# A change to a kernel

A Trainium2 kernel in raw Bass. Each change is traced through the code before it is run; then its result is given, and at the end why.

## The inputs

From the reference program:

~~~python
D_MODEL = 1024
BATCH = 1
SEQ = 512
DEPTH = 2
DEC_BATCH = 1
DEC_SEQ = 64
PAST_LEN = 256
CHUNK = 64
Q_BLOCK = 128
N_HEADS = 8
Q_LORA = 256
KV_LORA = 128
NOPE_DIM = 64
ROPE_DIM = 32
V_DIM = 64
QK_DIM = NOPE_DIM + ROPE_DIM
ATTN_W = N_HEADS * V_DIM
POOL_W = D_MODEL - ATTN_W
POOL_WINDOWS = (2, 4, 8, 16)
POOL_GROUPS = len(POOL_WINDOWS)
POOL_GC = POOL_W // POOL_GROUPS
POOL_HIST = max(POOL_WINDOWS) - 1
IN_W = Q_LORA + KV_LORA + ROPE_DIM + POOL_W
MIX_W = ATTN_W + POOL_W
D_FF = 128 * ((8 * D_MODEL // 3 + 127) // 128)
N_EXPERTS = 8
TOP_K = 2
D_EXPERT = D_FF // 2
N_DENSE = (DEPTH + 1) // 2
N_MOE = DEPTH // 2
ROPE_THETA = 10000.0
EPS = 1e-6
ATTN_SCALE = QK_DIM ** -0.5
NEG_INF = -1e30
kernel_name = 'hymba_mla_pool_stream_step'
~~~

The reference program's inputs, by name, type and shape:

~~~text
x_prompt: float32 [1, 512, 1024]
x_sample: float32 [1, 64, 1024]
c_prompt: float32 [1, 1024]
c_sample: float32 [1, 1024]
cache_ckv: float32 [2, 1, 256, 128]
cache_krope: float32 [2, 1, 256, 32]
state_pool: float32 [2, 1, 15, 512]
g_mix: float32 [2, 1024]
g_ffn: float32 [2, 1024]
w_ada: float32 [2, 1024, 6144]
b_ada: float32 [2, 6144]
w_in: float32 [2, 1024, 928]
g_q_lat: float32 [2, 256]
g_kv_lat: float32 [2, 128]
w_uq: float32 [2, 256, 768]
w_ukv: float32 [2, 128, 1024]
g_qn_nope: float32 [2, 64]
g_qn_rope: float32 [2, 32]
g_kn_nope: float32 [2, 64]
g_kn_rope: float32 [2, 32]
w_pool: float32 [2, 4, 128, 128]
pool_scale: float32 [2, 512]
w_out: float32 [2, 1024, 1024]
w_ffn_gate: float32 [1, 1024, 2816]
w_ffn_up: float32 [1, 1024, 2816]
w_ffn_down: float32 [1, 2816, 1024]
w_router: float32 [1, 1024, 8]
b_router: float32 [1, 8]
w_exp_gate: float32 [1, 8, 1024, 1408]
w_exp_up: float32 [1, 8, 1024, 1408]
w_exp_down: float32 [1, 8, 1408, 1024]
~~~

## The kernel

This version passes the check below. Parts that the changes do not touch are left out, as marked.

~~~python
import math
from contextlib import ExitStack
import concourse.bass as bass
from concourse import mybir
ALU = mybir.AluOpType
ACT = mybir.ActivationFunctionType
F32 = mybir.dt.float32
U32 = mybir.dt.uint32
F32R = mybir.dt.float32r
AX = mybir.AxisListType
P = 128
D = 1024
KD = D // P
T_P, T_S = 512, 64
T = T_P + T_S
HALF = T // 2
DEPTH = 2
# ... lines 18 to 21 left out
NOPE, ROPE, VD = 64, 32, 64
# ... lines 23 to 31 left out
GRP_T = 3
# ... lines 33 to 35 left out
MOE_SLOTS = 6
MOE_SLOT = 2048
# ... lines 38 to 46 left out
TILES = [(t * P, min(P, T - t * P)) for t in range((T + P - 1) // P)]
KEYS = T_P + PAST + T_S
KTILES = [(t * P, min(P, KEYS - t * P)) for t in range((KEYS + P - 1) // P)]
NT, NKT = len(TILES), len(KTILES)
EXT = HIST + T_P + HIST + T_S
S_AT = HIST + T_P
SLOTS = 5
SLOT = 2 * KF * P
# ... lines 55 to 114 left out
def build(nc, d, o):
    with ExitStack() as ctx:
        def sb(name, shape, dt=F32):
            return ctx.enter_context(nc.sbuf_tensor(name, shape, dt))
        def sem(name):
            return ctx.enter_context(nc.semaphore(name))
        PS = ctx.enter_context(nc.psum_tensor("PS", [P, 8, 512], F32))
        big = sb("big", [P, SLOTS * SLOT + KD * T])
# ... lines 123 to 130 left out
        mod = sb("mod", [P, DEPTH, 48, 2])
        amod = sb("amod", [P, DEPTH, 2, KD, 2])
        ident = sb("ident", [P, P])
# ... lines 134 to 142 left out
        cs, ptab, glat, pscale, iota8, before, econst, tok_id, iota, grow, br = [packed(name) for name, _ in PACK[:-1]]
# ... lines 144 to 149 left out
        tw = sb("tw", [P, NT, 4])
# ... lines 151 to 157 left out
        slot_tok = sb("slot_tok", [P, N_LIST * GRP_T], U32)
        group_tok = sb("group_tok", [P, GRP_T], U32)
        tabf = sb("tabf", [P, 16])
# ... lines 161 to 165 left out
        zeros = sb("zeros", [P, D // 8])
# ... lines 167 to 173 left out
        found0 = work[:, V_END:V_END + GRP_T * NT * P].rearrange("p (g t n) -> p g t n", g=GRP_T, t=NT)
# ... lines 175 to 197 left out
        bada = msb("bada", [P, DEPTH, 48])
# ... lines 199 to 212 left out
        dw_hi, dw_lo = dsb("dw_hi", [P, 2, D]), dsb("dw_lo", [P, 2, D])
        mid_hi, mid_lo = dsb("mid_hi", [P, KF, T]), dsb("mid_lo", [P, KF, T])
        dw3_hi, dw3_lo = [v[:, KF - 2:KF, :].rearrange("p k t -> p (k t)")[:, 0:D] for v in (mid_hi, mid_lo)]
# ... lines 216 to 218 left out
        w_hi = sb("w_hi", [P, 3, MOE_SLOT], F32R)
        w_lo = sb("w_lo", [P, 3, MOE_SLOT], F32R)
        hg_hi = sb("hg_hi", [P, KD, GRP], F32R)
        hg_lo = sb("hg_lo", [P, KD, GRP], F32R)
        mt_hi = sb("mt_hi", [P, KF, GRP], F32R)
        mt_lo = sb("mt_lo", [P, KF, GRP], F32R)
        expert_ring = big[:, 0:MOE_SLOTS * MOE_SLOT].rearrange("p (s n) -> p s n", s=MOE_SLOTS)
        rest = big[:, MOE_SLOTS * MOE_SLOT:]
        mg = rest[:, 0:GRP_T * D].rearrange("p (b t n) -> p b t n", b=2, t=GRP_T)
# ... lines 228 to 236 stand in the diff
        past_in = sem("past_in")
        out_sem = sem("stored")
        slot_full = [sem(f"slot_full{i}") for i in range(SLOTS)]
        expert_full = [sem(f"expert_full{i}") for i in range(MOE_SLOTS)]
        setup = sem("setup")
        gains_set = sem("gains_set")
        silu_c = sem("silu_c")
        ada_done, row_done, modT_done, mod_done, amod_done = sem("ada_done"), sem("row_done"), sem("modT_done"), sem("mod_done"), sem("amod_done")
        lat_in, mod_in = [sem("lat_in0"), sem("lat_in1")], sem("mod_in")
        c_in, c_cleared, wpool_in = sem("c_in"), sem("c_cleared"), sem("wpool_in")
        tab_done = sem("tab_done")
        squared, ssum_done, ms_done, rms_done, hn_done = sem("squared"), sem("ssum_done"), sem("ms_done"), sem("rms_done"), sem("hn_done")
        rinv_done, rb_done = sem("rinv_done"), sem("rb_done")
        h_prompt, h_sample = sem("h_prompt"), sem("h_sample")
        z_done, z_stat, zn_done, lat_T, lat_done = sem("z_done"), sem("z_stat"), sem("zn_done"), sem("lat_T"), sem("lat_done")
        kr_done = sem("kr_done")
        u_done, u_copied, win_done, d_done, pool_done, pool_copied = (
            sem("u_done"), sem("u_copied"), sem("win_done"), sem("d_done"), sem("pool_done"), sem("pool_copied"))
        qk_done, qk_sq, qk_sum, qk_rms, qk_norm, krc_done, qk_T, qk_copied = (
            sem("qk_done"), sem("qk_sq"), sem("qk_sum"), sem("qk_rms"), sem("qk_norm"), sem("krc_done"), sem("qk_T"), sem("qk_copied"))
        v_copied = sem("v_copied")
        s_done, max_done, exp_done, rsum_done, pT_done, pT_copied, pv_done, o_copied = (
            sem("s_done"), sem("max_done"), sem("exp_done"), sem("rsum_done"), sem("pT_done"), sem("pT_copied"), sem("pv_done"), sem("o_copied"))
        mask_in = sem("mask_in")
        y_done, x_done = sem("y_done"), sem("x_done")
        silu_done, mid_done, acc_done = (
            sem("silu_done"), sem("mid_done"), sem("acc_done"))
        h_split_hi, h_split_lo, dw_split_hi, dw_split_lo, mid_split_hi, mid_split_lo, dense_unit = (
            sem("h_split_hi"), sem("h_split_lo"), sem("dw_split_hi"), sem("dw_split_lo"), sem("mid_split_hi"), sem("mid_split_lo"),
            sem("dense_unit"))
        lg_done, top_done, tw_done, picked_done, rank_done, pos_done, tab_ready = (
            sem("lg_done"), sem("top_done"), sem("tw_done"), sem("picked_done"), sem("rank_done"), sem("pos_done"), sem("tab_ready"))
        rows_T, rows_copied, rows_stored, scattered, list_in = (
            sem("rows_T"), sem("rows_copied"), sem("rows_stored"), sem("scattered"), sem("list_in"))
        wr_in, lg_copied, found0_done, list0_done, tok0_done = (
            sem("wr_in"), sem("lg_copied"), sem("found0_done"), sem("list0_done"), sem("tok0_done"))
        zero_set, y_cleared, first_in = sem("zero_set"), sem("y_cleared"), [sem(f"first_in{t}") for t in range(GRP_T)]
        gathered, gtok_done, g_T, g_hi, g_lo = sem("gathered"), sem("gtok_done"), sem("g_T"), sem("g_hi"), sem("g_lo")
        hi_done, lo_done, unit_done = sem("hi_done"), sem("lo_done"), sem("unit_done")
# ... lines 276 to 281 stand in the diff
        y_dst = nc.dram_tensor("y_slots", ((N_LIST - 1) * GRP, D), F32, kind="Internal").ap()
        list_dst = nc.dram_tensor("slot_list", (N_LIST * GRP, 1), U32, kind="Internal").ap()
        def dense_buffers(g):
            return (dw3_hi, dw3_lo) if g == 2 else (dw_hi[:, g % 2, :], dw_lo[:, g % 2, :])
        def dense_half(u):
            if u < 2 * KF:
                return u // 2, u % 2 * D, D
# ... lines 289 to 297 left out
        class Chain:
            def __init__(self, eng, s):
                self.eng, self.s, self.n = eng, s, 0
            def step(self, ins):
                ins.then_inc(self.s, 1)
                self.n += 1
# ... lines 304 to 306 left out
        def _(sp):
# ... lines 308 to 326 left out
            def fill_ada(n):
                fill("ada", n, d["ada"][n // ADA_PARTS, n % ADA_PARTS], 2 * D)
            def fill_projections(l):
# ... lines 330 to 332 left out
                fill("u0", l, d["w_u"][l, 0], 2 * D)
                fill("u1", l, d["w_u"][l, 1], 2 * D)
# ... lines 335 to 346 left out
            sp.dma_start(ident[:], d["ident"]).then_inc(c_in, 16)
# ... lines 348 to 366 left out
            for n in range(2 * ADA_PARTS + 2, ADA_JOBS * ADA_PARTS):
# ... lines 368 to 370 left out
                if n == FIRST_A + 4:
                    store_caches(0)
                    fill("o0", 0, d["w_o"][0, 0], 2 * D)
            for j in range(1, 4):
                fill(f"o{j}", 0, d["w_o"][0, j], 2 * D)
            for e in range(N_DENSE_PARTS):
                for c in range(EXP_N):
                    fill("dense", e * EXP_N + c, d["w_gu"][e, c] if c < KF else d["w_dn"][e, c - KF], 2 * D if c < KF else SLOT)
# ... lines 379 to 390 left out
            for j in range(4):
                fill(f"o{j}", 1, d["w_o"][1, j], 2 * D)
            sp.wait_ge(zero_set, 2)
            sp.dma_start(y_dst.rearrange("(p g) (h n) -> p (g h) n", p=P, h=8),
                         zeros[:].unsqueeze(1).to_broadcast([P, 8 * (N_LIST - 1) * GRP_T, D // 8])).then_inc(y_cleared, 16)
# ... lines 396 to 406 left out
            for u in range(MOE_SLOTS):
                if u == 4:
                    for t, (at, n) in enumerate(TILES):
# ... lines 410 to 412 left out
                    sp.wait_ge(first_in[GRP_T - 1], 16)
                for s_ in range(u * MOE_SLOT // SLOT, ((u + 1) * MOE_SLOT - 1) // SLOT + 1):
# ... lines 415 to 426 left out
            for j in range(MAX_OVER):
                with sp.If(n_over > j):
                    e = sp.value_load(tab[0:1, 10 + j:11 + j], min_val=0, max_val=N_EXP - 1)
                    for u in range(UNITS_G):
                        expert_unit(e, u, (N_EXP + j) * UNITS_G + u - MOE_SLOTS + 1)
            for u in range(2):
# ... lines 433 to 438 stand in the diff
        def _(pe):
            def have(kind, n):
                pe.wait_ge(slot_full[SLOT_OF[kind, n]], 16 * FILL_OF[kind, n])
                return SLOT_OF[kind, n]
            def keep_clock(bank, count):
                for _ in range(count):
                    pe.matmul(PS[:, bank, 0:P], ident[:], ident[:], start=True, stop=True)
            def rms_sum(n):
# ... lines 447 to 449 left out
                if n == 2:
                    pe.wait_ge(acc_done, KD * N_DENSE_PARTS - 2)
                    keep_clock(0, 10)
                elif n:
                    pe.wait_ge(x_done, KD * (n // 2) + KD - 2)
                    keep_clock(4, 10)
# ... lines 456 to 459 left out
                if n:
                    keep_clock(0 if n == 2 else 4, 2)
            def rms_spread(n):
                pe.wait_ge(rinv_done, n + 1)
                for t in range(NORM_N):
                    at = t % 3 * NORM_T
                    mm = pe.matmul(PS[:, RMS_BANK[n] + t // 3, at:at + NORM_T], rms[:, 1, t:t + 1].to_broadcast([NORM_T, P]), ident[0:NORM_T, 0:NORM_T],
                                   start=True, stop=True)
                mm.then_inc(rb_done, 1)
                if n:
                    keep_clock(0 if n == 2 else 4, 6)
            def ada_turn(job):
                pe.wait_ge(row_done, job + 1)
                for b in range(2):
                    mm = pe.transpose(PS[:, 7, (2 + b) * P:(3 + b) * P], modrow[:, b * P:(b + 1) * P], ident[:])
                mm.then_inc(modT_done, 1)
            def ada_chunk(n):
# ... lines 477 to 480 left out
                for q in range(2):
                    k = 2 * part + q
                    for j in range(4):
                        at = q * D + j * ADA_W
# ... lines 485 to 494 left out
            def mixer(l):
                def latents(t):
                    at, n = TILES[t]
# ... lines 498 to 513 left out
                def latents_turn(t):
                    at, n = TILES[t]
# ... lines 516 to 713 left out
            def turn_rows():
# ... lines 715 to 732 left out
                for k in range(KD):
                    pe.wait_ge(h_prompt, KD * (2 * DEPTH - 1) + k + 1)
                    pe.wait_ge(h_sample, KD * (2 * DEPTH - 1) + k + 1)
# ... lines 736 to 752 left out
                for g in range(GRP_T):
                    list_tile(g)
                pe.wait_ge(rows_copied, NT)
                keep_clock(4, 24)
            def turn_first(t):
# ... lines 758 to 760 left out
                for k in range(KD):
                    mm = pe.matmul(PS[:, FIRST_BANK[t] + k // 4, (k % 4) * P:(k % 4 + 1) * P], hg[:, t, k * P:(k + 1) * P], ident[:],
                                   start=True, stop=True)
                mm.then_inc(g_T, 1)
            def turn_group(i, t):
                pe.wait_ge(gathered, i * 16 * GRP_T)
                pe.wait_ge(g_lo, i * GRP_T + t)
                for k in range(KD):
                    mm = pe.transpose(PS[:, 6 + k // 4, (k % 4) * P:(k % 4 + 1) * P], hg[:, t, k * P:(k + 1) * P], ident[:])
                mm.then_inc(g_T, 1)
            def group(i):
                n = pe.value_load(tab[0:1, bass.ds(i, 1)], min_val=1, max_val=GRP_T)
                def turn_pair(t, q):
                    for f in range(2 * q, min(2 * q + 2, KF)):
                        c, b = f // 4, f % 4
                        mm = pe.transpose(PS[:, 6 + f % 2, t * P:(t + 1) * P], mg[:, c % 2, t, b * P:(b + 1) * P], ident[:])
                    return mm
                for u, (w, c, j) in enumerate(EXPERT_UNITS):
                    if u in PAIR_AT:
                        q = PAIR_AT[u]
                        pe.wait_ge(gmid, i * 3 + q // 2 + 1)
                        pe.wait_ge(*((m_lo, i * N_TURNS + q) if q else (g_lo, (i + 1) * GRP_T)))
# ... lines 783 to 789 left out
                    if u == 2:
                        pe.wait_ge(g_lo, (i + 1) * GRP_T)
# ... lines 792 to 802 left out
                    def body(t):
                        if u == 0:
                            pe.wait_ge(g_lo, i * GRP_T + t + 1)
# ... lines 806 to 809 left out
                        for q in range(rows):
# ... lines 811 to 813 left out
                            for r, (x_, w_) in enumerate(((hi, W_hi), (hi, W_lo), (lo, W_hi))):
                                mm = pe.matmul(PS[:, first_bank + t, 0:cols], x_, w_, start=(k == 0 and r == 0), stop=(k == last and r == 2))
                        return mm
                    for t in range(GRP_T - 1, 0, -1):
# ... lines 818 to 820 left out
            def experts():
                turn_rows()
                for t in range(GRP_T):
                    turn_first(t)
                pe.wait_ge(tab_ready, 1)
                for q in range(N_EXP):
                    group(q)
                n_over = pe.value_load(tab[0:1, 12:13], min_val=0, max_val=MAX_OVER)
# ... lines 829 to 845 stand in the diff
            for n in range(2 * ADA_PARTS):
                if n == 2 * ADA_PARTS - 2:
                    rms_sum(0)
                if n == 2 * ADA_PARTS - 1:
                    rms_spread(0)
                ada_chunk(n)
                if n % ADA_PARTS == ADA_PARTS - 1:
                    ada_turn(n // ADA_PARTS)
            keep_clock(2, 8)
            for l in range(DEPTH):
# ... lines 856 to 866 left out
        def _(act):
# ... lines 868 to 886 left out
            def split_out(l, part):
# ... lines 888 to 895 left out
                at = (m % 2) * D + (1 - a) * 4 * P
# ... lines 897 to 914 left out
            def norm_root(n):
                act.wait_ge(ms_done, n + 1)
                act.activation(rms[:, 0, :], PS[0:NORM_T, RMS_BANK[n], 0:NORM_N], ACT.Sqrt, bias=eps[0:NORM_T, :], scale=1.0 / D).then_inc(rms_done, 1)
            def norm(n):
# ... lines 919 to 925 left out
                for k in range(KD):
                    act.wait_ge(hn_done, KD * n + k + 1)
                    act.activation(hT[:, k, 0:T_P], hT[:, k, 0:T_P], ACT.Identity, bias=mod[:, l, 24 * which + k, 0:1],
                                   scale=amod[:, l, which, k, 0:1]).then_inc(h_prompt, 1)
# ... lines 930 to 945 left out
            def mixer(l):
                for t, (at, n) in enumerate(TILES):
# ... lines 948 to 951 left out
                    for j, (c0, w) in enumerate(((0, Q_LORA), (Q_LORA, KV_LORA), (Q_LORA + KV_LORA, ROPE))):
                        chain.step(act.activation(sq[0:n, b, c0:c0 + w], PS[0:n, b, c0:c0 + w], ACT.Square,
                                                  scale=float(w) ** -0.5, accum_out=stat[0:n, b, j:j + 1]))
# ... lines 955 to 973 left out
                for j in range(QKT):
# ... lines 975 to 987 left out
                    act.activation(rst[0:n, j % 2, 8:16], stat[0:n, j % 2, 8:16], ACT.Sqrt, bias=eps[0:n, :],
                                   scale=1.0 / ROPE).then_inc(qk_rms, 1)
# ... lines 990 to 996 left out
                def pool_groups(i):
                    b, h = i // 2, i % 2
                    act.wait_ge(pool_done, 2 * POOL_G * l + i + 1)
                    act.activation(o_hi[:, 4 + b, h * HALF:(h + 1) * HALF], PS[:, POOL_BANK[i % 4], 0:HALF], ACT.Copy,
                                   scale=pscale[:, l, b:b + 1]).then_inc(pool_copied, 1)
# ... lines 1002 to 1027 left out
            def latents_out(l, t):
# ... lines 1029 to 1035 left out
                act.activation(ckvT[:, kat:kat + n], PS[:, 2 + t % 2, 2 * P:2 * P + n], ACT.Copy, scale=glat[:, l, 2:3]).then_inc(lat_done, 1)
            def heads_out(l, j):
                at, n = TILES[j] if j < NT else KTILES[j - NT]
                dst = (qT if j < NT else kT)[0:QK, :, at:at + n]
                for h in range(2):
                    act.wait_ge(qk_T, 2 * (QKT * l + j) + h + 1)
                    src = PS[0:QK, 4 + (2 * j + h) % 2, :].rearrange("p (b t) -> p b t", b=4)[:, :, 0:n]
                    act.activation(dst[:, 4 * h:4 * h + 4, :], src, ACT.Copy,
                                   scale=g96[:, l, (0 if j < NT else 1):(1 if j < NT else 2)]).then_inc(qk_copied, 1)
# ... lines 1045 to 1074 left out
            def turned_group(i, t, bank=6):
                act.wait_ge(g_T, i * GRP_T + t + 1)
                act.copy(hg_hi[:, :, t * P:(t + 1) * P], PS[:, bank:bank + 2, :].rearrange("p b (k t) -> p (b k) t", k=4)).then_inc(g_hi, 1)
            def group(i):
                n = act.value_load(tab[0:1, bass.ds(i, 1)], min_val=1, max_val=GRP_T)
                def wide(op, s, *after):
                    with act.If(n > 1):
                        for a in after:
                            act.wait_ge(*a)
                        op(GRP_T).then_inc(s, 1)
# ... lines 1085 to 1111 left out
            def experts():
                act.wait_ge(lg_done, 1)
                act.copy(rstd[0:N_EXP, 0:HALF], PS[0:N_EXP, 0, 0:HALF]).then_inc(lg_copied, 1)
                for t, (at, n) in enumerate(TILES):
# ... lines 1116 to 1119 left out
                act.activation(tw[:, :, 1:2], tw[:, :, 0:1], ACT.Exp).then_inc(top_done, 1)
                act.wait_ge(out_sem, 16 * 6 * DEPTH)
                act.wait_ge(y_done, KD * DEPTH)
                for u in range(2):
                    split_unit(0, u)
                for t in range(GRP_T):
                    turned_group(0, t, FIRST_BANK[t])
                act.wait_ge(tab_ready, 1)
                for q in range(N_EXP):
                    group(q)
                n_over = act.value_load(tab[0:1, 12:13], min_val=0, max_val=MAX_OVER)
# ... lines 1131 to 1136 stand in the diff
            act.wait_ge(setup, 1)
            squares(0)
            ada_rows(0)
            norm_root(0)
            ada_rows(1)
            for l in range(DEPTH):
# ... lines 1143 to 1150 left out
        def _(dve):
            chain = Chain(dve, dve_chain)
            def sum_squares(n, m):
                if m:
# ... lines 1155 to 1157 left out
                    dve.tensor_tensor(rstd[:], rstd[:], sqx[:, m % 2, :], ALU.add).then_inc(ssum_done, 1)
            def sum_squares_dense(e, m):
                if m:
# ... lines 1161 to 1163 left out
                    dve.tensor_tensor(rstd_d, rstd_d, sqx_d[:, m % 2, :], ALU.add).then_inc(ssum_done, 1)
# ... lines 1165 to 1174 left out
            def norm(n):
# ... lines 1176 to 1178 left out
                for k in range(KD):
                    dve.tensor_tensor(hT[:, k, :].rearrange("p (h t) -> p h t", h=2), x[:, k, :].rearrange("p (h t) -> p h t", h=2),
                                      PS[:, RMS_BANK[n]:RMS_BANK[n] + 2, 0:HALF], ALU.mult).then_inc(hn_done, 1)
# ... lines 1182 to 1188 left out
            def modulation(job):
                l, v = job // 6, job % 6
                dve.wait_ge(modT_done, job + 1)
                dve.tensor_tensor(mod[:, l, 8 * v:8 * v + 8, :].rearrange("p (j b) c -> p j b c", b=2),
                                  PS[:, 7, 2 * P:4 * P].rearrange("p (b j x) -> p j b x", b=2, j=4)[:, :, :, 0:2],
                                  bada[:, l, 8 * v:8 * v + 8].rearrange("p (j b) -> p j b", b=2).unsqueeze(3).to_broadcast([P, 4, 2, 2]),
                                  ALU.add).then_inc(mod_done, 1)
                if v % 3 == 1:
                    dve.wait_ge(mod_done, job + 1)
                    dve.scalar_tensor_tensor(out=amod[:, l, v // 3], in0=mod[:, l, 8 * v:8 * v + 8, :], scalar=1.0,
                                             in1=gmix[:, l, v // 3, :].unsqueeze(2).to_broadcast([P, KD, 2]),
                                             op0=ALU.add, op1=ALU.mult).then_inc(amod_done, 1)
# ... lines 1201 to 1205 left out
            def add_gated(bank, l, m, gate, last_sem):
                for h, c0, c1, a, cond in ((0, 0, HALF, 0, 0), (1, 0, T_P - HALF, HALF, 0), (1, T_P - HALF, HALF, T_P, 1)):
                    w = x[:, m, a:a + c1 - c0]
                    ins = dve.scalar_tensor_tensor(out=w, in0=PS[:, bank + h, c0:c1], scalar=mod[:, l, gate + m, cond:cond + 1],
                                                   in1=w, op0=ALU.mult, op1=ALU.add)
                ins.then_inc(last_sem, 1)
# ... lines 1212 to 1221 left out
            def mixer(l):
                for t, (at, n) in enumerate(TILES):
# ... lines 1224 to 1230 left out
                    dve.tensor_scalar(tok[0:n, b, Q_LORA:Q_LORA + KV_LORA], PS[0:n, b, Q_LORA:Q_LORA + KV_LORA], rst[0:n, b, 1:2],
                                      None, ALU.mult).then_inc(zn_done, 1)
# ... lines 1233 to 1242 left out
                def pool_diff(b):
# ... lines 1244 to 1250 left out
                    dve.scalar_tensor_tensor(out=dT[:, b, T_P:T], in0=s[:, S_AT + HIST:EXT], scalar=1.0 / w, in1=uE[:, b, S_AT + HIST:EXT],
                                             op0=ALU.mult, op1=ALU.subtract).then_inc(d_done, 1)
                for j in range(QKT):
# ... lines 1254 to 1258 left out
                    if j < NT:
                        heads = sq[0:n, b, :].rearrange("p (h c) -> p h c", h=NH)
                        chain.step(dve.tensor_reduce(stat[0:n, b, 0:8], heads[:, :, 0:NOPE], AX.X, ALU.add))
                        dve.tensor_reduce(stat[0:n, b, 8:16], heads[:, :, NOPE:QK], AX.X, ALU.add).then_inc(qk_sum, 1)
                    else:
                        heads = sq[0:n, b, 0:512].rearrange("p (h c) -> p h c", h=NH)
                        chain.step(dve.memset(stat[0:n, b, 8:16], 1.0))
                        dve.tensor_reduce(stat[0:n, b, 0:8], heads, AX.X, ALU.add).then_inc(qk_sum, 1)
# ... lines 1267 to 1279 left out
                    else:
                        r = rst[0:n, b, 0:8].unsqueeze(2).to_broadcast([n, NH, NOPE])
                        dve.tensor_tensor(rows[:, :, 0:NOPE], PS[0:n, b0, :].rearrange("p (h c) -> p h c", h=NH), r,
                                          ALU.mult).then_inc(qk_norm, 1)
# ... lines 1284 to 1316 left out
                def outputs_scale(i):
# ... lines 1318 to 1322 left out
                    dve.tensor_tensor(hT[:, 0:4, at:at + n], PS[:, O_BANK[i % 2], :].rearrange("p (b t) -> p b t", b=4)[:, :, 0:n],
                                      wide[:, :, 0:n], ALU.mult).then_inc(o_copied, 1)
# ... lines 1325 to 1330 left out
                def pool_lo(i):
# ... lines 1332 to 1334 left out
                    dve.scalar_tensor_tensor(out=o_lo[:, 4 + b, at], in0=PS[:, POOL_BANK[i % 4], 0:HALF], scalar=pscale[:, l, b:b + 1],
                                             in1=o_hi[:, 4 + b, at].bitcast(F32), op0=ALU.mult, op1=ALU.subtract).then_inc(o_lo_done, 1)
# ... lines 1337 to 1375 left out
            def route():
# ... lines 1377 to 1381 left out
                chain.step(dve.tensor_tensor(logit[:, 0:4, :], v[:, 0:4, :], brb, ALU.add))
                chain.step(dve.tensor_tensor(logit[0:T_S, 4, :], v[0:T_S, 4, :], br[0:T_S, :], ALU.add))
# ... lines 1384 to 1391 left out
                dve.tensor_tensor(tw[:, :, 0:1], top[:, :, 1:2], top[:, :, 0:1], ALU.subtract).then_inc(tw_done, 1)
# ... lines 1393 to 1397 left out
                chain.step(dve.tensor_tensor(picked[:, 0:NT, :], oh[:, 0], oh[:, 1], ALU.add))
# ... lines 1399 to 1403 left out
                chain.step(dve.scalar_tensor_tensor(out=place0[:], in0=rank[:, 0:NT, 0], scalar=1.0, in1=picked[:, 0:NT, 0], op0=ALU.add, op1=ALU.mult))
# ... lines 1405 to 1408 left out
                for g in range(GRP_T):
                    dve.scalar_tensor_tensor(out=found0[:, g], in0=place0[:].unsqueeze(2).to_broadcast([P, NT, P]), scalar=-float(g * P),
                                             in1=iota[:].unsqueeze(1).to_broadcast([P, NT, P]), op0=ALU.add, op1=ALU.is_equal).then_inc(found0_done, 1)
                for g in range(GRP_T):
# ... lines 1413 to 1417 left out
                big = over[:, 2, :]
                chain.step(dve.memset(over[:, 4, 0:1], 0.0))
                for e in range(1, N_EXP):
                    chain.sync()
                    chain.step(dve.tensor_tensor(over[:, 4, e:e + 1], over[:, 4, e - 1:e], big[:, e - 1:e], ALU.add))
                chain.sync()
                chain.step(dve.tensor_tensor(over[:, 5, :], over[:, 4, :], econst[:, 2, :], ALU.add))
                chain.sync()
                chain.step(dve.tensor_scalar(over[:, 5, :], over[:, 5, :], float(GRP), None, ALU.mult))
                chain.step(dve.tensor_scalar(pos_e[:, 0], rank[:, 0:NT, :], float(GRP), None, ALU.is_ge))
                chain.step(dve.tensor_tensor(pos_e[:, 1], rank[:, 0:NT, :], each(econst[:, 1, :]), ALU.add))
                chain.sync()
                chain.step(dve.tensor_tensor(pos_e[:, 0], pos_e[:, 0], each(over[:, 5, :]), ALU.mult))
                chain.sync()
                chain.step(dve.tensor_tensor(pos_e[:, 0], pos_e[:, 0], pos_e[:, 1], ALU.add))
                chain.sync()
                for k in range(2):
                    chain.step(dve.tensor_tensor(oh[:, k], oh[:, k], pos_e[:, 0], ALU.mult))
                chain.sync()
                for k in range(2):
                    chain.step(dve.tensor_reduce(pos_f[:, k, :], oh[:, k], AX.X, ALU.add))
                chain.sync()
                dve.tensor_copy(pos[:], pos_f[:]).then_inc(pos_done, 1)
                chain.step(dve.scalar_tensor_tensor(out=tabf[:, 0:N_EXP], in0=over[:, 0, :], scalar=1.0, in1=over[:, 1, :], op0=ALU.add, op1=ALU.add))
                chain.step(dve.tensor_reduce(tabf[:, 12:13], big, AX.X, ALU.add))
                for j in range(MAX_OVER):
                    chain.sync()
                    chain.step(dve.scalar_tensor_tensor(out=pos_e[:, 1, 0, :], in0=over[:, 4, :], scalar=float(j), in1=big, op0=ALU.is_equal, op1=ALU.mult))
                    chain.sync()
                    chain.step(dve.tensor_tensor(pos_e[:, 1, 1, :], pos_e[:, 1, 0, :], econst[:, 0, :], ALU.mult))
                    chain.step(dve.scalar_tensor_tensor(out=pos_e[:, 1, 2, :], in0=over[:, 3, :], scalar=1.0, in1=pos_e[:, 1, 0, :], op0=ALU.add, op1=ALU.mult))
                    chain.sync()
                    chain.step(dve.tensor_reduce(tabf[:, 10 + j:11 + j], pos_e[:, 1, 1, :], AX.X, ALU.add))
                    chain.step(dve.tensor_reduce(tabf[:, N_EXP + j:N_EXP + j + 1], pos_e[:, 1, 2, :], AX.X, ALU.add))
                chain.sync()
                chain.step(dve.tensor_scalar(tabf[:, 13:14], tabf[:, 12:13], float(N_EXP), None, ALU.add))
                chain.sync()
                dve.tensor_copy(tab[:, 0:14], tabf[:, 0:14]).then_inc(tab_ready, 1)
                dve.wait_ge(top_done, 1)
                chain.step(dve.tensor_scalar(tw[:, :, 2:3], tw[:, :, 1:2], 1.0, None, ALU.add))
# ... lines 1458 to 1464 stand in the diff
                w = UNIT_COLS[u]
                dve.tensor_tensor(w_lo[:, u % 3, 0:w], expert_ring[:, u % MOE_SLOTS, 0:w], w_hi[:, u % 3, 0:w].bitcast(F32),
                                  ALU.subtract).then_inc(lo_done, 1)
            def turned_group(i, t, bank=6):
                dve.wait_ge(g_hi, i * GRP_T + t + 1)
                dve.tensor_tensor(hg_lo[:, :, t * P:(t + 1) * P], PS[:, bank:bank + 2, :].rearrange("p b (k t) -> p (b k) t", k=4),
                                  hg_hi[:, :, t * P:(t + 1) * P].bitcast(F32), ALU.subtract).then_inc(g_lo, 1)
            def group(i):
                n = dve.value_load(tab[0:1, bass.ds(i, 1)], min_val=1, max_val=GRP_T)
                def wide(op, s, *after):
                    with dve.If(n > 1):
                        for a in after:
                            dve.wait_ge(*a)
                        op(GRP_T).then_inc(s, 1)
# ... lines 1479 to 1482 left out
                for u in range(UNITS_G):
                    if u in (4, 8, 12):
                        c = u // 4 - 1
                        part = mg[:, c % 2, :, 0:W_GU[c]]
                        wide(lambda q: dve.tensor_tensor(part[:, 0:q], part[:, 0:q], PS[:, 3:3 + q, 0:W_GU[c]], ALU.mult),
# ... lines 1488 to 1499 left out
            def experts():
# ... lines 1501 to 1503 left out
                dve.wait_ge(out_sem, 16 * 6 * DEPTH)
                dve.memset(tabf[:, 14:16], 0.0).then_inc(y_copied, 2)
                dve.wait_ge(tab_ready, 1)
                for t in range(GRP_T):
                    turned_group(0, t, FIRST_BANK[t])
                for q in range(N_EXP):
                    group(q)
                n_over = dve.value_load(tab[0:1, 12:13], min_val=0, max_val=MAX_OVER)
# ... lines 1512 to 1529 stand in the diff
                def finish(e, m):
                    dve.wait_ge(dense_unit, e * DENSE_UNITS + 2 * KF + 2 * m + 4)
                    add_gated(2 * (m % 4), l, m, 40, acc_done)
                    if m:
                        sum_squares_dense(e, m - 1)
                for e in range(N_DENSE_PARTS):
                    for u in range(DENSE_UNITS):
# ... lines 1537 to 1539 left out
                        if turned:
# ... lines 1541 to 1543 left out
                            dve.tensor_tensor(mid[:, c % 2, :].rearrange("p (h t) -> p h t", h=2), sg[:, c % 2, :].rearrange("p (h t) -> p h t", h=2),
                                              PS[:, b0 + 2:b0 + 4, 0:HALF], ALU.mult).then_inc(mid_done, 1)
# ... lines 1546 to 1569 left out
            for l in range(DEPTH):
                if l:
                    norm(2 * l)
                if l == 0:
# ... lines 1574 to 1576 left out
                    dve.tensor_scalar(g96[:, :, 0], g96[:, :, 0], SCALE, None, ALU.mult).then_inc(gains_set, 1)
# ... lines 1578 to 1581 left out
        def _(pool):
            chain = Chain(pool, pool_chain)
            def tables(l):
# ... lines 1585 to 1587 left out
                for j, tab in enumerate((qtab, ktab)):
                    for half, lo, hi in ((0, 0, ROPE), (1, 0, hr), (1, hr, ROPE)):
                        ga, gb = (lo, hi) if half == 0 else (hr - lo, hr - lo + hr)
                        pool.tensor_tensor(tab[:, half, :, lo:hi], cs[:, half, :, lo:hi],
                                           grow[:, l, j, ga:gb].unsqueeze(1).to_broadcast([P, NT, hi - lo]), ALU.mult).then_inc(tab_done, 1)
            def norm(n):
# ... lines 1594 to 1596 left out
                for k in range(KD):
                    pool.wait_ge(hn_done, KD * n + k + 1)
                    pool.tensor_scalar(hT[:, k, T_P:T], hT[:, k, T_P:T], amod[:, l, which, k, 1:2], mod[:, l, 24 * which + k, 1:2],
                                       ALU.mult, ALU.add).then_inc(h_sample, 1)
            def windows(l):
                pool.wait_ge(setup, l + 1)
                pool.wait_ge(past_in, 64 * (l + 1))
                for b in range(POOL_G):
# ... lines 1605 to 1608 left out
                    for i in range(b + 1):
# ... lines 1610 to 1612 left out
                        chain.step(pool.tensor_tensor(dst[:, lo:EXT], src[:, lo:EXT], src[:, lo - step:EXT - step], ALU.add))
                        chain.sync()
                        src = dst
                    pool.tensor_tensor(src[:, HIST:HIST + 16], src[:, HIST:HIST + 16], ptab[:, b, :], ALU.mult).then_inc(win_done, 1)
# ... lines 1617 to 1627 left out
            for l in range(DEPTH):
# ... lines 1629 to 1637 left out
            for t in range(GRP_T):
# ... lines 1639 to 1643 left out
            for k in range(2):
                for t, (at, n) in enumerate(TILES):
                    pool.indirect_dma_start(list_dst, bass.IndirectOffsetOnAxis(pos[0:n, k, t:t + 1], 0), tok_u[0:n, t:t + 1],
                                            None).then_inc(scattered, 16)
            def gather(i):
                pool.tensor_copy(group_tok[:], slot_tok[:, bass.ds(i * GRP_T, GRP_T)]).then_inc(gtok_done, 1)
                pool.wait_ge(gtok_done, i)
                n = pool.value_load(tab[0:1, bass.ds(i - 1, 1)], min_val=1, max_val=GRP_T)
                for t in range(GRP_T):
# ... lines 1653 to 1657 left out
            with pool.Fori(0, pool.value_load(tab[0:1, 13:14], min_val=N_EXP, max_val=N_EXP + MAX_OVER)) as i:
                pool.wait_ge(g_T, (i + 1) * GRP_T)
                n = gather(i + 1)
                dst = y_dst.rearrange("(g t p) n -> g p t n", t=GRP_T, p=P)[bass.ds(i, 1)].rearrange("a p t n -> (a p) t n")
# ... lines 1662 to 1667 left out
            groups = pool.value_load(tab[0:1, 13:14], min_val=N_EXP, max_val=N_EXP + MAX_OVER)
            pool.wait_ge(y_stored, (groups + 1) * 16)
            pool.value_load(tab[0:1, bass.ds(groups - 1, 1)], min_val=1, max_val=GRP_T)
            for t, (at, n) in enumerate(TILES):
                if t >= 4:
                    pool.wait_ge(back_T, t - 3)
# ... lines 1674 to 1679 stand in the diff
    pos = np.concatenate([np.arange(T_P), PAST + np.arange(T_S), np.zeros(NT * P - T)]).astype(np.float32)
    ang = (pos[:, None] * inv[None, :]).astype(np.float32).astype(np.float64)
    c, s = np.cos(ang), np.sin(ang)
    cs = np.stack([np.concatenate([c, c], 1), np.concatenate([-s, s], 1)]).astype(np.float32)
    cs = cs.reshape(2, NT, P, ROPE).transpose(2, 0, 1, 3)
    ptab = np.ones((P, POOL_G, 16), np.float32)
# ... lines 1686 to 1690 left out
    before = (p[:, None] < p[None, :]).astype(np.float32)
# ... lines 1692 to 1695 left out
    at = 2 * np.arange(MASKS)[:, None]
# ... lines 1697 to 1700 left out
    return {"chunk_mask": mask, "before": before, "econst": econst, "tok_id": tok_id, "tok_u": tok_id.astype(np.uint32),
            "iota": np.tile(p[None, :] + 1.0, (P, 1)).astype(np.float32),
            "ident": np.eye(P, dtype=np.float32), "cs": cs, "ptab": ptab, "iota8": iota8}
def kernel(**inp):
# ... lines 1705 to 1711 left out
    w_in = a["w_in"].reshape(DEPTH, KD, P, -1)
    w_lat = w_in[..., :LAT].transpose(0, 2, 1, 3)
    w_ukv = a["w_ukv"].reshape(DEPTH, KV_LORA, NH, NOPE + VD)
    w_ukv = np.concatenate([w_ukv[..., :NOPE].reshape(DEPTH, KV_LORA, -1), w_ukv[..., NOPE:].reshape(DEPTH, KV_LORA, -1)], -1)
    w_uq = a["w_uq"].reshape(DEPTH, 2, P, NH * QK).transpose(0, 2, 1, 3).reshape(DEPTH, P, -1)
    w_pool = a["w_pool"].transpose(0, 2, 1, 3).reshape(DEPTH, P, -1)
# ... lines 1718 to 1724 left out
    def expert_chunks(g, u, dn):
        gu = [w.reshape(N_EXP, 2, 4, P, F_EXP).transpose(0, 1, 3, 2, 4) for w in (g, u)]
        dn = dn.reshape(N_EXP, KF, P, D).transpose(0, 2, 1, 3)
# ... lines 1728 to 1735 left out
    def split(w):
        return w[0].reshape(D, N_DENSE_PARTS, F_EXP).transpose(1, 0, 2)
    arrays = {
        "x": x.T.reshape(KD, P, T).transpose(1, 0, 2),
        "c": c.T.reshape(KD, P, 2).transpose(1, 0, 2),
        "ada": a["w_ada"].reshape(DEPTH, ADA_PARTS, 2, P, 6, D).transpose(0, 4, 1, 3, 2, 5).reshape(ADA_JOBS, ADA_PARTS, P, -1),
# ... lines 1742 to 1744 left out
        "krope": a["cache_krope"].reshape(DEPTH, 2, P, ROPE),
        "ckv": a["cache_ckv"][:, 0].transpose(0, 2, 1),
        "hist": a["state_pool"][:, 0].reshape(DEPTH, HIST, POOL_G, P).transpose(0, 3, 2, 1),
        "w_t0": w_lat[:, :, 0:4].reshape(DEPTH, P, -1),
        "w_t1": w_lat[:, :, 4:8].reshape(DEPTH, P, -1),
# ... lines 1750 to 1754 left out
        "w_dn": out_blocks(a["w_ffn_down"][0].reshape(N_DENSE_PARTS, F_EXP, D), 2),
# ... lines 1756 to 1760 left out
    consts.update(glat=np.concatenate([cols(a["g_q_lat"]), cols(a["g_kv_lat"])], 1).transpose(2, 0, 1), g96=g96,
                  grow=np.tile(np.stack([a["g_qn_rope"], a["g_kn_rope"]], 1)[None], (P, 1, 1, 1)),
                  pscale=cols(a["pool_scale"]).transpose(2, 0, 1), br=np.tile(a["b_router"][0][None], (P, 1)))
# ... lines 1764 to 1779 left out
~~~

## The check

Each version is built for the chip and then run in the instruction-level simulator with its race detector on. The run must end, and the outputs must be finite and agree with the reference within bounds. A version can fail by a data race, a semaphore race, a deadlock, NaN or inf, wrong values, a read of memory that it has not written, or a refusal by the build. The simulator fills memory that was never written with NaN and refuses most reads of bytes that still belong to an earlier tile.

## Change 1, to the kernel above

~~~diff
--- before.py
+++ after.py
@@ -228,9 +228,8 @@
         yg = rest[:, 0:GRP_T * D].rearrange("p (t n) -> p t n", t=GRP_T)
         hg = rest[:, GRP_T * D:2 * GRP_T * D].rearrange("p (t n) -> p t n", t=GRP_T)
         h_rows = big[:, SLOTS * SLOT - NT * D:SLOTS * SLOT].rearrange("p (t n) -> p t n", t=NT)
-        back = big[:, 2 * MOE_SLOT:2 * MOE_SLOT + 2 * NT * P + 8 * D]
-        weigh = back[:, 0:2 * NT * P].rearrange("p (t k n) -> p t k n", t=NT, k=2)
-        found = back[:, 2 * NT * P:].rearrange("p (t k n) -> p t k n", t=4, k=2)
+        found = big[:, 2 * MOE_SLOT:2 * MOE_SLOT + 8 * D].rearrange("p (t k n) -> p t k n", t=4, k=2)
+        gated = rest[:, GRP_T * D:GRP_T * D + NT * 4 * P].rearrange("p (t k n) -> p t k n", t=NT, k=4)
         ow_hi_done, ow_lo_done, oh_done, o_hi_done, o_lo_done = (
             sem("ow_hi_done"), sem("ow_lo_done"), sem("oh_done"), sem("o_hi_done"), sem("o_lo_done"))
         const_in, x_in = sem("const_in"), sem("x_in")
@@ -276,6 +275,7 @@
         gsilu, gmid, m_T, m_hi, m_lo, y_copied, y_stored = (
             sem("gsilu"), sem("gmid"), sem("m_T"), sem("m_hi"), sem("m_lo"), sem("y_copied"), sem("y_stored"))
         back_in, weighed, back_T, added = [sem(f"back_in{t}") for t in range(NT)], sem("weighed"), sem("back_T"), sem("added")
+        weights_set, groups_done, combined, gate_done, half_added = sem("weights_set"), sem("groups_done"), sem("combined"), sem("gate_done"), sem("half_added")
         act_chain, dve_chain, pool_chain = sem("act_chain"), sem("dve_chain"), sem("pool_chain")
         PARTS = N_DENSE_PARTS
         row_dst = nc.dram_tensor("h_rows", (T, D), F32, kind="Internal").ap()
@@ -433,6 +433,7 @@
                 expert_unit(0, u, n_over * UNITS_G + N_EXP * UNITS_G + u - MOE_SLOTS + 1)
             for t, (at, n) in enumerate(TILES):
                 sp.wait_ge(added, t + 1)
+                sp.wait_ge(half_added, t + 1)
                 sp.dma_start(o["y"][:, :, at:at + n], x[:, :, at:at + n]).then_inc(out_sem, 16)
             sp.wait_ge(out_sem, 16 * (6 * DEPTH + NT))
         @block.tensor
@@ -829,17 +830,16 @@
                 with pe.If(n_over > 0):
                     with pe.Fori(0, n_over) as q:
                         group(q + N_EXP)
-                pe.wait_ge(weighed, 1)
-                keep_clock(6, 40)
-                pe.wait_ge(weighed, 2 * NT)
+                pe.wait_ge(groups_done, 1)
+                keep_clock(6, 90)
                 for t, (at, n) in enumerate(TILES):
-                    pe.wait_ge(back_in[t], 32)
+                    pe.wait_ge(combined, t + 1)
                     if t >= 4:
                         pe.wait_ge(added, t - 3)
+                        pe.wait_ge(gate_done, t - 3)
                     for k in range(KD):
-                        for j in range(2):
-                            mm = pe.matmul(PS[:, 2 * (t % 4) + k // 4, (k % 4) * P:(k % 4) * P + n], found[0:n, t % 4, j, k * P:(k + 1) * P],
-                                           weigh[0:n, t, j, 0:n], start=(j == 0), stop=(j == 1))
+                        mm = pe.transpose(PS[:, 2 * (t % 4) + k // 4, (k % 4) * P:(k % 4) * P + n], found[0:n, t % 4, 1, k * P:(k + 1) * P],
+                                          ident[0:n, 0:n])
                     mm.then_inc(back_T, 1)
             pe.wait_ge(silu_c, 1)
             pe.wait_ge(c_in, 32)
@@ -1131,6 +1131,27 @@
                 with act.If(n_over > 0):
                     with act.Fori(0, n_over) as q:
                         group(q + N_EXP)
+                def weigh_first(t):
+                    n = TILES[t][1]
+                    act.wait_ge(back_in[t], 32)
+                    act.activation(found[0:n, t % 4, 0, :], found[0:n, t % 4, 0, :], ACT.Copy, scale=tw[0:n, t, 3:4]).then_inc(weighed, 1)
+                def gate_half(t):
+                    n = TILES[t][1]
+                    cond = 0 if t < 4 else 1
+                    act.wait_ge(back_T, t + 1)
+                    for k in range(4):
+                        ins = act.activation(gated[:, t, k, 0:n], PS[:, 2 * (t % 4) + 1, k * P:k * P + n], ACT.Copy,
+                                             scale=mod[:, DEPTH - 1, 44 + k, cond:cond + 1])
+                    ins.then_inc(gate_done, 1)
+                act.wait_ge(weights_set, 1)
+                weigh_first(0)
+                for t in range(1, NT):
+                    if t < 4:
+                        weigh_first(t)
+                    gate_half(t - 1)
+                    if t == 4:
+                        weigh_first(t)
+                gate_half(NT - 1)
             act.wait_ge(c_in, 32)
             act.wait_ge(c_cleared, 1)
             act.activation(scT[:, :, 0:2], cT[:], ACT.Silu).then_inc(silu_c, 1)
@@ -1458,7 +1479,7 @@
                 chain.sync()
                 chain.step(dve.reciprocal(tw[:, :, 3:4], tw[:, :, 2:3]))
                 chain.sync()
-                chain.step(dve.tensor_tensor(tw[:, :, 2:3], tw[:, :, 1:2], tw[:, :, 3:4], ALU.mult))
+                dve.tensor_tensor(tw[:, :, 2:3], tw[:, :, 1:2], tw[:, :, 3:4], ALU.mult).then_inc(weights_set, 1)
             def split_unit(i, u):
                 i, u = i + u // UNITS_G, u % UNITS_G
                 dve.wait_ge(hi_done, i * UNITS_G + u + 1)
@@ -1512,18 +1533,26 @@
                 with dve.If(n_over > 0):
                     with dve.Fori(0, n_over) as q:
                         group(q + N_EXP)
-                for t, (at, n) in enumerate(TILES):
-                    for j in range(2):
-                        dve.tensor_scalar(weigh[0:n, t, j, 0:n], ident[0:n, 0:n], tw[0:n, t, 3 - j:4 - j], None, ALU.mult).then_inc(weighed, 1)
+                dve.memset(tabf[:, 14:16], 0.0).then_inc(groups_done, 1)
+                combine(0)
                 for t in range(NT):
+                    if t + 1 < 4:
+                        combine(t + 1)
                     add_back(t)
+                    if t + 1 == 4:
+                        combine(t + 1)
+            def combine(t):
+                n = TILES[t][1]
+                dve.wait_ge(weighed, t + 1)
+                dve.scalar_tensor_tensor(out=found[0:n, t % 4, 1, :], in0=found[0:n, t % 4, 1, :], scalar=tw[0:n, t, 2:3],
+                                         in1=found[0:n, t % 4, 0, :], op0=ALU.mult, op1=ALU.add).then_inc(combined, 1)
             def add_back(t):
                 at, n = TILES[t]
                 dve.wait_ge(back_T, t + 1)
                 cond = 0 if t < 4 else 1
-                for k in range(KD):
+                for k in range(4):
                     w = x[:, k, at:at + n]
-                    ins = dve.scalar_tensor_tensor(out=w, in0=PS[:, 2 * (t % 4) + k // 4, (k % 4) * P:(k % 4) * P + n],
+                    ins = dve.scalar_tensor_tensor(out=w, in0=PS[:, 2 * (t % 4), k * P:k * P + n],
                                                    scalar=mod[:, DEPTH - 1, 40 + k, cond:cond + 1], in1=w, op0=ALU.mult, op1=ALU.add)
                 ins.then_inc(added, 1)
             def ffn(l):
@@ -1674,6 +1703,9 @@
                 for k in range(2):
                     pool.indirect_dma_start(found[0:n, t % 4, k, :], None, y_dst, bass.IndirectOffsetOnAxis(pos[0:n, k, t:t + 1], 0)
                                             ).then_inc(back_in[t], 16)
+            for t, (at, n) in enumerate(TILES):
+                pool.wait_ge(gate_done, t + 1)
+                pool.tensor_tensor(x[:, 4:8, at:at + n], x[:, 4:8, at:at + n], gated[:, t, :, 0:n], ALU.add).then_inc(half_added, 1)
 def constants():
     import numpy as np
     inv = (1.0 / (10000.0 ** (np.arange(0, ROPE, 2, dtype=np.float32) / np.float32(ROPE)))).astype(np.float32)
~~~

### Trace

1. Diff in order.
- Views: `back` and `weigh` go. `found` becomes `big[:, 4096:12288]`, and `gated` is `rest[:, 3072:5632]`.
- Semaphores: five added (`weights_set, groups_done, combined, gate_done, half_added`).
- SP: an extra `half_added` wait before each y store.
- PE: waits `groups_done`, runs 90 clock matmuls in bank 6, then transposes `found[..., 1, :]` into banks 2(t%4) and +1.
- ACT: `weigh_first` and `gate_half`, reading the odd bank and writing `gated`.
- DVE route: last `tw` op now increments `weights_set` instead of the chain.
- DVE: memset for `groups_done`, `combine`, and `add_back` cut to k 0..3.
- Pool: adds `gated` into `x[:, 4:8]`.

2. Sizes. D_FF is 2816 and an expert has 1408 = 11*128, so KF = 11 and SLOT = 2816. `big` holds 14080 + 4608 = 18688 floats. `rest` starts at 12288 and has 6400. `found` needs 4*2*1024 = 8192 and ends exactly at 12288. `gated` needs 5*4*128 = 2560 and ends at 5632, under 6400. No new allocation is made, and both rearranges divide evenly.

3. Does `found` at 4096 hit live expert weights? It covers ring slots 2 to 5. SP's trailing `for u in range(2)` fills units 0 and 1, and `expert_ring[:, u % MOE_SLOTS]` puts those in slots 0 and 1. Splits of the last group read slots 2 to 5. The last group's y needs its last matmuls, which need those splits. Pool gathers only after `pool.wait_ge(y_stored, (groups + 1) * 16)`. The store code is left out, but the wait covers every group. The old `found` started at 5376, inside slot 2 as well, and its tail reached 1280 floats into `yg`; the new one does not.

4. Does `gated` collide with `hg` (`rest[:, 3072:6144]`)? Pool's loop does `gather(i + 1)` even on the last trip, so a late DMA into `hg` exists. PE's `turn_group` waits `gathered` at i*16*GRP_T before reading it, and ACT's `turned_group` waits `g_T` before its copy. Both calls inside `group` are in left-out lines, but Pool's `g_T` counts need three per group. ACT writes `gated` only after `back_T`, which PE raises after its own groups; the skill's PSUM page says matmuls complete in program order. DMA in, PE read and ACT write are therefore ordered. `mg` and `yg` end at 3072. Each t has its own part of `gated`, so nothing is reused.

5. Weights. `tw[..., 3:4]` is written, then `chain.sync()`, then the op that increments `weights_set`. ACT waits for 1, so column 3 is visible. DVE reads column 2 in `combine` with no chain wait of its own: stale on the same engine? `dve.wait_ge(weighed, t + 1)` needs ACT, which first passed `weights_set`; the full producer has completed. Dropping a `chain.step` also drops its Python count, so later syncs still match.

6. Trips for t=0. Pool's two gathers bring `back_in[0]` to 32. ACT scales k=0 by column 3, `weighed` 1. DVE waits 1, computes k1*col2 + k0 into k1, `combined` 1. DVE never waits `back_in`, yet the DMA precedes ACT's wait, which precedes `weighed`. PE waits 1, eight transposes, `back_T` 1. The old weights were `3 - j`: j=0 column 3, j=1 column 2; same pairing.

7. Reuse at t=4. Pool waits `back_T` 1 and overwrites `found[.., 0, .., :]`. PE has read k=1, and DVE's read of k=0 preceded `combined` 1. PE waits `combined` 5, `added` 1 and `gate_done` 1 before writing banks 0 and 1. Both readers are covered.

8. Deadlock by hand. ACT order: w0, w1, g0, w2, g1, w3, g2, g3, w4, g4. DVE: c0, c1, a0, c2, a1, c3, a2, a3, c4, a4. PE's fourth tile needs `combined` 4, hence w3 and c3. w3 sits behind g1 (`back_T` 2), and c3 behind a1 (`back_T` 2); PE needs only `combined` 2 for that. g3 and a3 need `back_T` 4, available. Then w4, c4 and PE t=4 (`gate_done` is at least 1 by g0). Pool issues every gather before its first `gate_done` wait, and its only throttle is `back_T` 1. SP waits at the end. No cycle.

9. PSUM banks. DVE reads 2(t%4) and ACT reads 2(t%4)+1: for t=0 banks 0 and 1, for t=3 banks 6 and 7. PE meanwhile writes the next pair. Can ACT g3 in bank 7 overlap PE t=4? That writes banks 0 and 1. Can DVE and ACT meet in one bank while skewed? Their parities always differ.

10. `keep_clock(6, 90)` follows `groups_done`. DVE raises it after its own group work, including reads in bank 6 that wait on ACT's `g_hi`. ACT's analogous `m_hi` reads are in omitted lines; the old release, `weighed` 1, came from DVE at that same place. PE's first transposes in banks 0 and 1 wait `combined`, which also includes ACT's passage through its groups. The added memset touches `tabf[:, 14:16]`, while the table copy reads only columns 0:14.

11. Transpose shapes: input [n, 128], identity [n, n], output [128, n]; at t=4 n=64, columns k*128..+64. No accumulation is needed. Head k=4..7 lands in bank +1 at (k%4)*128, and ACT reads `k * P` with scale `44 + k`; DVE takes `40 + k`. `cond` becomes 1 at t=4 on both. The feature mapping agrees.

12. Legality. Pool reads `x` and `gated`, both SBUF, so its lack of PSUM access is not touched. ACT's Copy with a per-partition scale already appears with `pscale`. DVE's combine has two SBUF inputs starting at partition 0. Two operands of shape [128, 4, n] match.

13. Final x. DVE writes rows 0:4 and Pool rows 4:8, disjoint. Earlier DVE writes of x rows 4:8 precede Pool through `combined`, PE, `back_T`, ACT and `gate_done`. SP waits `added` t+1 and `half_added` t+1, each from one engine in order. The out_sem total is unchanged.

14. Names and counts. `combine` is defined beside `add_back`, before `experts` is called. The printed semaphores plus five stay below the 256 on the core, of which some are reserved. `weighed` now has one incrementing engine and one waiter.

15. Weighing: no fault was followed to an end. The riskiest new access is ACT's write of `gated` over `hg`, closed by `act.wait_ge(back_T, t + 1)` behind PE's `gathered` wait. Omitted lines in `gather` and the group bodies leave some doubt. The forecast is that the check passes.

Verdict before the run: it passes the check (chance of passing: 88 in 100).

### Result

The version passed the check. It also gave the right result on a Trainium2 chip.

## Why change 1 passed

A near version failed with a data race:

~~~text
PsumBankConflict: PSUM bank conflict (core 0): PE WRITE(PS) and the earlier Activation READ(PS) both use PSUM bank 6, partitions 0-31, and nothing orders them: the earlier instruction is Activation instruction #849 and engine PE is only synchronized with Activation instructions through #846.
Prior Instruction I-18251 : ACT TensorCopy wait:S[g_T]>=27 out=[dt.float32r@hg_hi_set+256:[[3072, 128], [384, 8], [1, 128]]] in=[dt.float32@PS_set+3072:[[4096, 128], [1, 1024]]]  update:S[g_hi]++1
[cut]
~~~

From that version to this one:

~~~diff
--- before.py
+++ after.py
@@ -276,5 +276,5 @@
             sem("gsilu"), sem("gmid"), sem("m_T"), sem("m_hi"), sem("m_lo"), sem("y_copied"), sem("y_stored"))
         back_in, weighed, back_T, added = [sem(f"back_in{t}") for t in range(NT)], sem("weighed"), sem("back_T"), sem("added")
-        weights_set, combined, gate_done, half_added = sem("weights_set"), sem("combined"), sem("gate_done"), sem("half_added")
+        weights_set, groups_done, combined, gate_done, half_added = sem("weights_set"), sem("groups_done"), sem("combined"), sem("gate_done"), sem("half_added")
         act_chain, dve_chain, pool_chain = sem("act_chain"), sem("dve_chain"), sem("pool_chain")
         PARTS = N_DENSE_PARTS
@@ -831,5 +831,6 @@
                     with pe.Fori(0, n_over) as q:
                         group(q + N_EXP)
-                keep_clock(6, 110)
+                pe.wait_ge(groups_done, 1)
+                keep_clock(6, 90)
                 for t, (at, n) in enumerate(TILES):
                     pe.wait_ge(combined, t + 1)
@@ -1533,4 +1534,5 @@
                     with dve.Fori(0, n_over) as q:
                         group(q + N_EXP)
+                dve.memset(tabf[:, 14:16], 0.0).then_inc(groups_done, 1)
                 combine(0)
                 for t in range(NT):
~~~

The place that could break most easily is `keep_clock(6, 90)`: 90 PE writes into bank 6, just after the group loop, whose turning step uses that bank. ACT's `turned_group` reads banks 6 and 7 and raises `g_hi`. DVE's `turned_group` waits `g_hi` at `i * GRP_T + t + 1` before its own read.

The old kernel held PE with `pe.wait_ge(weighed, 1)`, an increment DVE issued after its groups. The change moves `weighed` to ACT and releases PE instead with `dve.memset(...).then_inc(groups_done, 1)`.

The near version had neither wait. The message names a PE write against the ACT read that waits `g_T`>=27 and raises `g_hi`. As 27 = 8*3+3, this is the third tile of group index 8, which Pool's `gather(i + 1)` brings in on its trip i = 7. PE was synchronized only through ACT #846, not #849.

Here DVE's wait for that `g_hi` comes before the memset, so PE inherits the order. The calls inside `group` are left out; the message's `g_hi` read and the pass fit this. The deciding rule is from the PSUM page and the message: two engines on one bank and quadrant must be ordered, whatever the data. `combined` guards only the later transposes.

The trace in hindsight. The forecast was right. Step 10 decided it: it placed `groups_done` behind DVE reads "that wait on ACT's `g_hi`", the exact order the near version lacked. Step 15 ranked the write of `gated` over `hg` as riskiest, while the near version shows bank 6 breaking first. Sizes, slots, the ACT and DVE orders and the semaphore values recount correctly. Steps 3, 4 and 10 rested partly on left-out lines of the y store, `gather` and the group bodies; the checker's pass settles those doubts for the simulator, and the chip run gave the right result.

To carry over. When a change moves a semaphore to another engine or drops a wait, check each PSUM bank that the waiting engine writes next, filler matmuls included, against the last reader on every other engine, and find the wait chain that covers that reader.
